# A change to a kernel

A Trainium2 kernel in raw Bass. Each change is traced through the code before it is run; then its result is given, and at the end why.

## The inputs

From the reference program:

~~~python
D_MODEL = 1024
BATCH = 1
SEQ = 512
DEPTH = 2
CONF_WIDTH = 512
CONF_KERNEL = 31
SC_WIDTH = 512
SC_KERNEL = 3
MLA_HEADS = 8
QK_NOPE = 64
QK_ROPE = 32
V_HEAD = 64
Q_LORA = 384
KV_LORA = 256
MLA_WIDTH = MLA_HEADS * V_HEAD
ROPE_THETA = 10000.0
Q_BLOCK = 128
N_BRANCH = 3
LN_EPS = 1e-5
RMS_EPS = 1e-6
DEEPNORM_ALPHA = (2 * DEPTH) ** 0.25
DEEPNORM_BETA = (8 * DEPTH) ** -0.25
ADA_SCALE = 0.5
IN_SIZES = (2 * CONF_WIDTH, CONF_WIDTH, 3 * SC_WIDTH, SC_WIDTH, Q_LORA, KV_LORA, QK_ROPE, MLA_WIDTH, N_BRANCH * D_MODEL)
D_IN = 2 * CONF_WIDTH + CONF_WIDTH + 3 * SC_WIDTH + SC_WIDTH + Q_LORA + KV_LORA + QK_ROPE + MLA_WIDTH + N_BRANCH * D_MODEL
CTX_LEN = 256
GRID_W = 64
N_MIXERS = 2
EXPAND = 2
D_INNER = EXPAND * D_MODEL
MLSTM_HEADS = 4
MLSTM_HEAD_DIM = D_INNER // MLSTM_HEADS
CHUNK = 64
CONV_K = 3
FOURIER_GROUPS = 8
FOURIER_GROUP_DIM = D_INNER // FOURIER_GROUPS
N_MLSTM_LAYERS = (DEPTH + 1) // 2
N_FOURIER_LAYERS = DEPTH // 2
EPS = 1e-6
H = MLSTM_HEADS
def setup_inputs(seed=0):
    out = dict(first_inputs(seed))
    for name, value in second_inputs(seed + 1).items():
        if name != "x":
            out[name + "_2"] = value
    return out
def setup_inputs(seed=0):
    import zlib
    import numpy as np
    out = dict(_drawn_inputs(seed))
    spreads = {}
    factors = {'b_ada': 8.0,
     'conv_a_w': 2.808,
     'conv_a_b': 8.0,
     'ln_a_g': 8.0,
     'ln_a_b': 8.0,
     'q_norm_g': 8.0,
     'kv_norm_g': 8.0,
     'w_uq': 8.0,
     'w_ukv': 4.372,
     'w_c_out': 4.558,
     'm_conv_b_2': 3.446,
     'm_b_i_2': 8.0}
    for name, (base, spread) in spreads.items():
        noise = np.random.default_rng([zlib.crc32(name.encode()), seed]).standard_normal(out[name].shape)
        drawn = base * np.exp(spread * noise) if base else spread * noise
        out[name] = __import__('jax').numpy.asarray(drawn.astype(out[name].dtype))
    for name, factor in factors.items():
        out[name] = (out[name] * factor).astype(out[name].dtype)
    return out
~~~

## The kernel

This version passes the check below. Parts that the changes do not touch are left out, as marked.

~~~python
from contextlib import ExitStack
import numpy as np
import concourse.bass as bass
from concourse import mybir
F32 = mybir.dt.float32
F32R = mybir.dt.float32r
I32 = mybir.dt.int32
ACT = mybir.ActivationFunctionType
ALU = mybir.AluOpType
AX = mybir.AxisListType.X
D = 1024
KT = D // 128
S = 512
L1 = 2
WA = 512
NA = WA // 128
TAPS_A, TAPS_B = 31, 3
HEADS, NOPE, ROPE, VH = 8, 64, 32, 64
# ... lines 19 to 22 left out
SM_SCALE = (NOPE + ROPE) ** -0.5
CTX = 256
SEQ = CTX + S
# ... lines 26 to 29 left out
DH = E2 // MH
# ... lines 31 to 33 left out
HP = S // 2 + 2
# ... lines 35 to 78 left out
def program(nc, io, known):
    ctx = ExitStack()
    with ctx:
# ... lines 82 to 88 left out
        KB = 1024
        R_H, R_U, R_W = 0, 16 * KB, 48 * KB
        R_ADA, R_L, R_B = 84 * KB, 92 * KB, 122 * KB
        R_T, R_Q, R_V, R_C = 138 * KB, 148 * KB, 180 * KB, 196 * KB
        T = 2 * KB
        x = at(R_H, [128, KT, S])
        uH, uL = at(R_U, [128, KT, S], F32R), at(R_U + 16 * KB, [128, KT, S], F32R)
# ... lines 96 to 117 left out
        a_gate, o_t = at(R_H, [128, NA, S]), at(R_H + 8 * KB, [128, NA, S])
        rope = at(R_C, [128, S])
        ident, mask, ones = (at(R_C + T + 512 * i, [128, 128]) for i in range(3))
# ... lines 121 to 135 left out
        banks = [ctx.enter_context(nc.psum_tensor(f"bank{i}", [128, 512], F32)) for i in range(8)]
        x_park = nc.dram_tensor("x_park", [KT, 128, S], F32, kind="Internal").ap()
        pe_done, act_done, dve_done = sem("pe_done"), sem("act_done"), sem("dve_done")
# ... lines 139 to 146 left out
        xcH, xcL = at(100 * KB, [128, NC, SEQ], F32R), at(112 * KB, [128, NC, SEQ], F32R)
# ... lines 148 to 155 left out
        c_acc = [at((182 + 3 * i) * KB, [128, SEQ]) for i in range(2)]
        gate_w = at(188 * KB, [128, 3 * NC, 128], F32R)
        c_sig = at(194 * KB, [128, SEQ])
# ... lines 159 to 163 left out
        xm_t = at(84 * KB, [128, NC, SEQ])
        y_a = at(84 * KB, [128, NC, S])
        vH, vL = at(96 * KB, [128, 6, DH], F32R), at(108 * KB, [128, 6, DH], F32R)
# ... lines 167 to 185 left out
        f_uH, f_uL = at(F0, [128, 2, S], F32R), at(F0 + 4 * KB, [128, 2, S], F32R)
        f_yH, f_yL = at(F0 + 8 * KB, [128, 4, 256], F32R), at(F0 + 12 * KB, [128, 4, 256], F32R)
# ... lines 188 to 204 left out
        AB = {key: BASE_A + i for i, key in enumerate(A_ORDER)}
        def B_Z(h): return BASE_B + PER_HEAD_B * h
        def B_W(h): return BASE_B + PER_HEAD_B * h + 8
# ... lines 208 to 213 stand in the diff
        P, A, Dn = cp.when, ca.when, cd.when
        def V(name, l=0, j=0, n=1):
            return vec[:, VEC[name, l] + j:VEC[name, l] + j + n]
# ... lines 217 to 228 left out
        UNITS = [(i, h) for i in range(4) for h in range(HEADS)]
# ... lines 230 to 235 left out
        def _(sp):
            sp.dma_start(c_in[:], io["c_cols"]).then_inc(consts_landed, 16)
            sp.dma_start(vec[:], io["vectors"]).then_inc(consts_landed, 16)
            sp.dma_start(ident[:], io["ident"]).then_inc(consts_landed, 16)
# ... lines 240 to 274 left out
        def _(act):
            split = [0]
            def split_to(n):
                while split[0] < min(n, NBLOCKS):
# ... lines 279 to 282 left out
                    act.activation(w_hi[b % RING][:], w_raw[b % RING][:], ACT.Copy).then_inc(weights_hi, 1)
# ... lines 284 to 294 left out
            act.activation(c_t[:], c_in[:], ACT.Tanh, scale=0.5).then_inc(act_done, a("c_tanh"))
# ... lines 296 to 302 left out
            def u_high(l, j):
# ... lines 304 to 306 left out
                act.activation(uH[:, j, :], tmp[U_TMP[j % 3]][:], ACT.Copy).then_inc(act_done, a(l, "uH", j))
            for l in range(L1):
# ... lines 309 to 336 left out
                act.activation(tmp[2][:], banks[2][:], ACT.Sqrt, bias=eps_rms[:], scale=1.0 / QL).then_inc(act_done, a(l, "q_std"))
# ... lines 338 to 340 left out
                for j in range(3):
                    act.wait_ge(dve_done, Dn(l, "qn", j))
                    act.activation(qnH[:, j, :], q_lat[:, j, :], ACT.Copy).then_inc(act_done, a(l, "qnH", j))
# ... lines 344 to 346 left out
                act.activation(tmp[0][:], banks[2][:], ACT.Sqrt, bias=eps_rms[:], scale=1.0 / KVL).then_inc(act_done, a(l, "kv_std"))
                for j in range(2):
                    act.wait_ge(dve_done, Dn(l, "kn", j))
                    act.activation(knH[:, j, :], kv_lat[:, j, :], ACT.Copy).then_inc(act_done, a(l, "knH", j))
# ... lines 351 to 359 left out
                unit = [0]
                def exp_unit():
# ... lines 362 to 367 left out
                    act.activation(prob[:, u % 2, 0:n], banks[3 + u % 2][:, 0:n], ACT.Exp, bias=nb[:, u % 2:u % 2 + 1],
                                   scale=SM_SCALE, accum_out=rs[:, u % 2:u % 2 + 1]).then_inc(act_done, a(l, "exp", u))
# ... lines 370 to 417 left out
                for j in range(NA):
                    def mid(j=j):
# ... lines 420 to 424 left out
                        act.activation(tmp[0][:], banks[j % 2][:], ACT.Tanh, scale=0.5).then_inc(act_done, a(l, "ag", j))
                        split_to(B_AG(l) + j + 1 + RING)
                    units(24 + j, mid)
                for j in range(NA):
# ... lines 429 to 433 left out
                    act.activation(tmp[0][:], banks[j % 2][:], ACT.Tanh, scale=0.5).then_inc(act_done, a(l, "cg", j))
# ... lines 435 to 438 left out
                    act.activation(cH[:, j, :], tmp[1][:], ACT.Copy, scale=0.5).then_inc(act_done, a(l, "cH", j))
# ... lines 440 to 458 left out
                act.activation(tmp[2][:], banks[3][:], ACT.Sqrt, bias=eps_ln[:], scale=1.0 / WA).then_inc(act_done, a(l, "a_std"))
                merge_gate(0, 1)
                for j in range(NA):
# ... lines 462 to 467 left out
                    act.activation(tmp[j % 2][:], a_acc[:, j, :], ACT.Tanh, scale=0.5).then_inc(act_done, a(l, "a_tanh", j))
                merge_gate(0, 2)
                for j in range(NA):
                    act.wait_ge(dve_done, Dn(l, "a_out", j))
                    act.activation(aH[:, j, :], a_acc[:, j, :], ACT.Copy, scale=0.25).then_inc(act_done, a(l, "aH", j))
                    if j:
                        merge_gate(1, j - 1)
                for q in range(4):
# ... lines 476 to 479 left out
                    for c in range(2):
# ... lines 481 to 485 left out
                        act.activation(mH[:, j, :], sig[3 * c][:], ACT.Copy, scale=0.5).then_inc(act_done, a(l, "mH", j))
# ... lines 487 to 508 left out
                act.activation(tmp[2][:], banks[3][:], ACT.Sqrt, bias=eps_ln[:], scale=1.0 / D).then_inc(act_done, a(l, "x_std"))
# ... lines 510 to 530 left out
            act.wait_ge(dve_done, Dn("n0", "uL", KT - 1))
# ... lines 532 to 534 left out
            def xm_evac(h, c):
# ... lines 536 to 540 left out
                if n >= 2:
                    act.wait_ge(xm_parked[c % 2], 16 * (n // 2))
                    act.wait_ge(dve_done, Dn("pads", *divmod(n - 2, NC)))
                    act.wait_ge(dve_done, Dn("xmL", *divmod(n - 2, NC)))
                act.activation(b[:, CTX:], banks[c % 2][:], ACT.Copy).then_inc(act_done, a("xm_l", h, c))
                act.activation(b[:, 0:CTX], banks[2 + c % 2][:, 0:CTX], ACT.Copy).then_inc(act_done, a("xm", h, c))
# ... lines 547 to 549 left out
                if n:
                    act.wait_ge(pe_done, P("gate_x", *divmod(n - 1, NC)))
                    act.wait_ge(dve_done, Dn("xmL", *divmod(n - 1, NC)))
                act.activation(xmH[:], b[:], ACT.Copy).then_inc(act_done, a("xmH", h, c))
# ... lines 554 to 565 stand in the diff
            xc_evac(0, 0)
            for c in (1, 2, 3):
                xm_evac(0, c)
                xc_evac(0, c)
            for h in range(MH):
                if h + 1 < MH:
                    xm_evac(h + 1, 0)
                for e in range(NC):
                    act.wait_ge(pe_done, P("q", h, e))
                    act.activation(qH[:, e, :], banks[e % 2][:], ACT.Copy).then_inc(act_done, a("qH", h, e))
                    if h or e:
                        act.wait_ge(pe_done, P("gate_q", *divmod(NC * h + e - 1, NC)))
                        act.wait_ge(dve_done, Dn("qcL", *divmod(NC * h + e - 1, NC)))
                    act.activation(qcH[:], banks[2 + e % 2][:, 0:CTX], ACT.Copy).then_inc(act_done, a("qcH", h, e))
                    if e % 2:
                        split_to(AB["q", h, e // 2] + 1 + RING)
                for e in range(NC):
                    act.wait_ge(pe_done, P("k", h, e))
                    act.activation(kH[:, e, CTX:], banks[e % 2][:], ACT.Copy, scale=DH ** -0.5).then_inc(act_done, a("kH", h, e))
                    act.activation(kH[:, e, 0:CTX], banks[2 + e % 2][:, 0:CTX], ACT.Copy, scale=DH ** -0.5).then_inc(act_done, a("kcH", h, e))
                    if e % 2:
                        split_to(AB["k", h, e // 2] + 1 + RING)
                for i in range(4):
# ... lines 589 to 595 left out
                    act.activation(xm_f[1][:, CTX:], banks[4][:], ACT.Copy).then_inc(act_done, a("s_l", h, i))
                    act.activation(xm_f[1][:, 0:CTX], banks[5][:, 0:CTX], ACT.Copy).then_inc(act_done, a("s", h, i))
# ... lines 598 to 607 left out
            for bank, lo, hi in ((banks[6], 0, CTX), (banks[7], CTX, SEQ)):
                act.activation(g_in[0:8, lo:hi], bank[64:72, 0:hi - lo], ACT.Copy).then_inc(act_done, a())
                act.activation(g_z[32:40, lo:hi], bank[96:104, 0:hi - lo], ACT.Copy).then_inc(act_done, a("g_low", lo))
# ... lines 611 to 615 left out
            act.activation(m_cols[:, :, 2:4, :], m_cols[:, :, 2:4, :], ACT.Exp, scale=-1.0).then_inc(act_done, a("guard"))
            def load_xm(h):
                for c in range(NC):
                    act.dma_start(xm_t[:, c, :], xm_park[h, c]).then_inc(xm_back, 16)
# ... lines 620 to 630 left out
            for h in range(MH):
                for c in range(NC):
                    if h:
                        act.wait_ge(dve_done, Dn("yL", h - 1, c))
                    act.dma_start(y_b[:, c, :], xc_park[h, c]).then_inc(xc_back, 16)
                for t in range(6):
# ... lines 637 to 643 stand in the diff
                    act.activation(g_row[:, k, 0:CTX], banks[2 + k][:, 0:CTX], ACT.Copy).then_inc(act_done, a("g_row", h, k))
                def weights_dir(i):
                    d0, d1 = CTX + 128 * i, CTX + 128 * (i + 1)
# ... lines 647 to 656 left out
                for i in range(4):
                    weights_dir(i)
                    act.wait_ge(pe_done, P("o", h, i))
                    act.wait_ge(dve_done, Dn("ya", *divmod(NC * h + i - 1, NC)) if h or i else Dn("m_cols"))
                    act.activation(t2[0][:], banks[0][:], ACT.Tanh, scale=0.5).then_inc(act_done, a("o", h, i))
                    split_to(B_Z(h) + 2 * i + 1 + RING)
                    act.wait_ge(pe_done, P("z", h, i))
                    act.activation(t2[1][:], banks[1][:], ACT.Tanh, scale=0.5).then_inc(act_done, a("z", h, i))
                    split_to(B_Z(h) + 2 * i + 2 + RING)
                    act.wait_ge(pe_done, P("p_t", h, i))
                    if h or i:
                        act.wait_ge(pe_done, P("pv", *divmod(4 * h + i - 1, 4)))
                    act.activation(ptH[:, 0:CTX], banks[2][:, 0:CTX], ACT.Copy).then_inc(act_done, a())
                    act.activation(ptH[:, CTX:], banks[3][:], ACT.Copy).then_inc(act_done, a("ptH", h, i))
# ... lines 671 to 674 left out
                for c in range(NC):
# ... lines 676 to 678 left out
                    act.activation(yH[:, c, :], t2[2 + c % 2][:], ACT.Copy, scale=0.25).then_inc(act_done, a("yH", h, c))
# ... lines 680 to 685 left out
            norm_squares(x, KT, S, ("n1",), ("x2", MH - 1))
            norm_high(uH, S, lambda j: ada[:, 4, j:j + 1], ("n1",))
            act.wait_ge(dve_done, Dn("n1", "uL", KT - 1))
            act.dma_start(d_raw[:], io["dft"]).then_inc(dft_landed, 16)
            act.wait_ge(dft_landed, 16)
            act.activation(dft1H[:].rearrange("p k c -> p (k c)"), d_raw[:, 0:512], ACT.Copy).then_inc(act_done, a())
            act.activation(dft2H[:].rearrange("p k c -> p (k c)"), d_raw[:, 512:], ACT.Copy).then_inc(act_done, a("dftH"))
            def fu_evac(g):
                for c in range(2):
                    act.wait_ge(pe_done, P("fu", g, c))
                    if g:
                        act.wait_ge(pe_done, P("st1", g - 1, 3))
                    act.activation(f_uH[:, c, :], banks[c][:], ACT.Copy).then_inc(act_done, a("f_uH", g, c))
                    split_to(B_FU(g) + c + 1 + RING)
            def fy_evac(g):
                for t in range(4):
# ... lines 702 to 708 stand in the diff
                    act.wait_ge(dve_done, Dn("f_sym", g - 1))
                act.activation(f_b[:], banks[5][:, 0:HP], ACT.Copy, scale=V("not_first")).then_inc(act_done, a("f_b", g))
                for c in range(2):
                    act.wait_ge(pe_done, P("fz", g, c))
                    if g:
                        act.wait_ge(dve_done, Dn("f_yL", g - 1, c))
                    act.activation(f_s[c][:], banks[c][:], ACT.Tanh, scale=0.5).then_inc(act_done, a("fz", g, c))
                    split_to(B_FZ(g) + c + 1 + RING)
                for c in range(2):
                    act.wait_ge(dve_done, Dn("fy", g, c))
                    act.activation(fyH[:, 2 * g + c, :], f_s[c][:], ACT.Copy, scale=0.5).then_inc(act_done, a("fyH", g, c))
# ... lines 720 to 736 left out
        def _(dve):
# ... lines 738 to 743 left out
            def low(dst, src, hi, *label):
                dve.tensor_tensor(dst, src, hi.bitcast(F32), ALU.subtract).then_inc(dve_done, d(*label))
            def twice_sigmoid_times(dst, tanh, by, *label):
                dve.scalar_tensor_tensor(dst, tanh, 1.0, by, ALU.add, ALU.mult).then_inc(dve_done, d(*label))
            def low_of(scale, dst, src, hi, *label):
                dve.scalar_tensor_tensor(dst, src, scale, hi.bitcast(F32), ALU.mult, ALU.subtract).then_inc(dve_done, d(*label))
            dve.memset(ones[:], 1.0).then_inc(dve_done, d())
            dve.memset(eps_ln[:], LN_EPS).then_inc(dve_done, d())
            dve.memset(eps_rms[:], RMS_EPS).then_inc(dve_done, d("consts"))
            dve.wait_ge(consts_landed, 64)
            dve.wait_ge(pos_landed, 16)
# ... lines 755 to 760 stand in the diff
            wd()
            dve.tensor_scalar(ang, ang, r_freq, None, ALU.mult).then_inc(dve_done, d())
            wd()
# ... lines 764 to 775 left out
            wa("c_tanh")
# ... lines 777 to 796 left out
            def ada_out(row, bias, first, n, at=0):
                dve.tensor_tensor(ada[:, row, first:first + n], banks[7][:, at + first:at + first + n],
                                  V("b_ada", bias, first, n), ALU.add).then_inc(dve_done, d())
# ... lines 800 to 826 left out
            for l in range(L1):
# ... lines 828 to 895 left out
                unit, conv = [0], [0]
# ... lines 897 to 908 left out
                def o_unit(u):
# ... lines 910 to 914 left out
                    if i and h == 0:
                        wp(l, "o_t", i - 1)
# ... lines 917 to 919 left out
                def o_turn(i):
                    wp(l, "o_t", i)
                    if l:
                        dve.wait_ge(x_parked, 16 * KT)
                    dve.tensor_copy(o_t[:, :, i * 128:(i + 1) * 128],
                                    banks[5][:].rearrange("p (c q) -> p c q", c=NA)).then_inc(dve_done, d(l, "o_t", i))
                def conv_a(n):
                    while n and conv[0] < conv_ready[0] * TAPS_A:
                        j, k = conv[0] // TAPS_A, conv[0] % TAPS_A
                        src = a_pad[:, j, k:k + S]
                        if k == 0:
                            wd()
                            dve.tensor_scalar(a_acc[:, j, :], src, V("conv_a_w", l, j * TAPS_A), V("conv_a_b", l, j),
                                              ALU.mult, ALU.add).then_inc(dve_done, d(l, "tap", j, 0))
                        else:
                            wd(l, "tap", j, k - 1)
                            dve.scalar_tensor_tensor(a_acc[:, j, :], src, V("conv_a_w", l, j * TAPS_A + k), a_acc[:, j, :],
# ... lines 937 to 939 left out
                def units(step, middle):
                    n = units_of(step)
                    for k in range(max(n, 1)):
                        if n:
                            max_unit()
                        if k == 0:
                            conv_a(CONV_RATE)
# ... lines 947 to 955 stand in the diff
                    units(2 * j, lambda: None)
                    def mid(j=j):
# ... lines 958 to 962 left out
                for j in range(NA):
                    units(8 + 4 * j, lambda: None)
                    def mid(j=j):
# ... lines 966 to 976 left out
                        w = lambda k: V("conv_b_w", l, TAPS_B * j + k)
# ... lines 978 to 1010 left out
                for j in range(NA):
# ... lines 1012 to 1015 left out
                    dve.tensor_tensor(tmp[1][:], tmp[0][:], o_t[:, j, :], ALU.mult).then_inc(dve_done, d(l, "c", j))
# ... lines 1017 to 1075 left out
            def norm_scales(row, g, label):
                dve.tensor_scalar(scale1[:, 0, :], ada[:, row, KT:2 * KT], 1.0, None, ALU.add).then_inc(dve_done, d())
                wd()
                dve.tensor_tensor(scale1[:, 1, :], scale1[:, 0, :], V("norm_g", 0, KT * g, KT), ALU.mult).then_inc(dve_done, d())
# ... lines 1080 to 1092 left out
            def norm_low(j, hi, lo, cols, shift, label):
                wa(*label, "uH", j)
                dve.scalar_tensor_tensor(lo[:, j, :], tmp[3 + j % 2][:, 0:cols], shift(j), hi[:, j, :].bitcast(F32),
                                         ALU.add, ALU.subtract).then_inc(dve_done, d(*label, "uL", j))
# ... lines 1097 to 1107 left out
            def xm_parts(h, c):
                wa("xmH", h, c)
                low(xmL[:], xm_f[c % 2][:], xmH[:], "xmL", h, c)
                if h or c:
                    wd("conv", *divmod(NC * h + c - 1, NC))
# ... lines 1113 to 1115 left out
            def conv(h, c):
                w = lambda k: V("m_conv_w", 0, 9 * (NC * h + c) + k)
                bias = V("m_conv_b", 0, NC * h + c)
                acc = c_acc[c % 2]
# ... lines 1120 to 1122 left out
                if n >= 2:
                    wa("xcH", *divmod(n - 2, NC))
# ... lines 1125 to 1133 left out
                        dve.scalar_tensor_tensor(out, src, w(k), out, ALU.mult, ALU.add).then_inc(dve_done, d())
                cd.also("conv", h, c)
            def xc_parts(h, c):
# ... lines 1137 to 1143 stand in the diff
                if h:
                    wp("gate_k", h - 1, NC - 1)
                wd()
# ... lines 1147 to 1161 left out
            for h in range(MH):
                if h + 1 < MH:
                    xm_parts(h + 1, 0)
                for e in range(NC):
                    wa("qH", h, e)
                    low(qL[:, e, :], banks[e % 2][:], qH[:, e, :], "qL", h, e)
                    wa("qcH", h, e)
                    low(qcL[:], banks[2 + e % 2][:, 0:CTX], qcH[:], "qcL", h, e)
# ... lines 1170 to 1227 left out
            def weigh(h, i):
# ... lines 1229 to 1246 left out
                if h or i:
                    wp("p_t", *divmod(4 * h + i - 1, 4))
# ... lines 1249 to 1253 left out
                    dve.scalar_tensor_tensor(p_sum[:, lo:hi], w_dir[:, 1, lo:hi], den[:, 1:2], p_sum[:, lo:hi], ALU.mult, ALU.add)\
                        .then_inc(dve_done, d())
                cd.also("p_sum", h, i)
# ... lines 1257 to 1263 stand in the diff
                    if i < 3:
                        wd()
                        diag(h, i + 1)
# ... lines 1267 to 1272 left out
                    twice_sigmoid_times(t2[1][:], t2[1][:], banks[1][:], "z_gate", h, i)
                    wd()
                    twice_sigmoid_times(y_a[:, i, :], t2[0][:], t2[1][:])
                    dve.scalar_tensor_tensor(y_b[:, i, :], y_b[:, i, :], V("m_skip", 0, n), t2[1][:], ALU.mult, ALU.mult)\
                        .then_inc(dve_done, d("ya", h, i))
                    wa("ptH", h, i)
                    low(ptL[:, 0:CTX], banks[2][:, 0:CTX], ptH[:, 0:CTX])
                    low(ptL[:, CTX:], banks[3][:], ptH[:, CTX:], "ptL", h, i)
# ... lines 1281 to 1293 left out
                for c in range(NC):
# ... lines 1295 to 1297 left out
                    dve.scalar_tensor_tensor(t, banks[4 + c % 2][:], V("m_ln_w", 0, NC * h + c), y_a[:, c, :], ALU.mult, ALU.mult)\
# ... lines 1299 to 1302 left out
                    low_of(0.25, yL[:, c, :], t, yH[:, c, :], "yL", h, c)
                for j in range(KT):
                    wp("out", h, j)
                    dve.scalar_tensor_tensor(x[:, j, :], banks[j % 2][:], ada[:, 2, 2 * KT + j:2 * KT + j + 1], x[:, j, :],
                                             ALU.mult, ALU.add).then_inc(dve_done, d("x2", h, j))
                wd()
            norm_scales(4, 1, "n1")
            norm_parts(x, uH, uL, S, lambda j: ada[:, 4, j:j + 1], ("n1",))
            wa("dftH")
            low(dft1L[:].rearrange("p k c -> p (k c)"), d_raw[:, 0:512], dft1H[:].rearrange("p k c -> p (k c)"))
            low(dft2L[:].rearrange("p k c -> p (k c)"), d_raw[:, 512:], dft2H[:].rearrange("p k c -> p (k c)"), "dftL")
            def fu_parts(g):
                for c in range(2):
                    wa("f_uH", g, c)
                    low(f_uL[:, c, :], banks[c][:], f_uH[:, c, :], "f_uL", g, c)
# ... lines 1318 to 1324 stand in the diff
                wd()
                dve.tensor_tensor(f_t[:, 0, 0:n], banks[4][:, 0:n], f_b[:, 0:n], ALU.subtract).then_inc(dve_done, d())
# ... lines 1327 to 1333 left out
                for c in range(2):
                    wa("fz", g, c)
                    twice_sigmoid_times(f_s[c][:], f_s[c][:], banks[c][:], "fz", g, c)
                    wd()
                    dve.tensor_tensor(f_s[c][:], f_s[c][:], f_t[:, c, :], ALU.mult).then_inc(dve_done, d("fy", g, c))
                for c in range(2):
                    wa("fyH", g, c)
                    low_of(0.5, fyL[:, 2 * g + c, :], f_s[c][:], fyH[:, 2 * g + c, :], "f_yL", g, c)
# ... lines 1342 to 1356 left out
            for j in range(KT):
                dve.scalar_tensor_tensor(x[:, j, :], x[:, j, :], V("norm_f", 0, j), f_rstd[:], ALU.mult, ALU.mult)\
                    .then_inc(dve_done, d("out", j))
        @block.tensor
        def _(pe):
            def product(out, wh, wl, xh, xl, start, stop):
                pe.matmul(out, wh, xh, start=start, stop=False)
                pe.matmul(out, wh, xl, start=False, stop=False)
                return pe.matmul(out, wl, xh, start=False, stop=stop)
# ... lines 1366 to 1368 left out
            def chunk(out, tiles, label, ends=()):
                for n, (b, s, xh, xl) in enumerate(tiles):
# ... lines 1371 to 1373 left out
                    mm = product(out, wh, wl, xh, xl, n == 0, n == len(tiles) - 1)
                    if b in ends and n + 1 < len(tiles) and tiles[n + 1][0] != b:
                        mm.then_inc(pe_done, p("block", b))
                mm.then_inc(pe_done, p(*label))
# ... lines 1378 to 1383 left out
            def first_chunks(out, b, labels, ready):
                for k in range(KT):
                    pe.wait_ge(dve_done, ready(k))
                    for n, bank in enumerate(out):
                        if k == 0:
                            pe.wait_ge(weights_lo, b + n + 1)
                        wh, wl = w_at(b + n, k)
                        mm = product(bank[:], wh, wl, uH[:, k, :], uL[:, k, :], k == 0, k == KT - 1)
                        if k == KT - 1:
                            mm.then_inc(pe_done, p(*labels[n]))
                            cp.also("block", b + n)
            def ada_columns(part, sums, taken):
                for which, acc in enumerate(sums):
                    for j in range(4):
                        o = 24 * which + 4 * part + j
                        mm = pe.matmul(banks[7][:, o:o + 1], acc[:, 128 * j:128 * (j + 1)], ones[:, 0:1], start=True, stop=True)
                mm.then_inc(taken, 1)
# ... lines 1401 to 1417 left out
            for l in range(L1):
# ... lines 1419 to 1459 left out
                for t in range(4):
                    pe.wait_ge(act_done, A(l, "v", t - 2) if t >= 2 else A(l, "k", 6 + t))
                    for k in range(2):
                        vh, vl = (w[(b + k) % RING][:].rearrange("p (h c) -> p h c", h=HEADS)[:, :, NOPE:] for w in (w_hi, w_lo))
                        xh, xl = knH[:, k, t * 128:(t + 1) * 128], knL[:, k, t * 128:(t + 1) * 128]
                        mm = product(banks[t % 2][:], xh, xl, vh, vl, k == 0, k == 1)
                    mm.then_inc(pe_done, p(l, "v", t))
                cp.also("block", b)
                cp.also("block", b + 1)
                unit = [0]
                def score_unit():
                    u = unit[0]
                    i, h = UNITS[u]
                    if u == 0:
                        pe.wait_ge(act_done, A(l, "v", 3))
                        pe.wait_ge(dve_done, Dn(l, "k_pe", HEADS - 1))
# ... lines 1476 to 1479 left out
                def pv_unit(u):
                    i, h = UNITS[u]
                    pe.wait_ge(act_done, A(l, "probs_t", u))
                    if u >= 2:
                        pe.wait_ge(dve_done, Dn(l, "o", u - 2))
                    for t in range(i + 1):
                        mm = pe.matmul(banks[6 if u % 2 else 2][:, 0:VH], prob_t[:, u % 2, t * 128:(t + 1) * 128],
                                       v_tok[:, t, h * VH:(h + 1) * VH], start=(t == 0), stop=(t == i))
                    mm.then_inc(pe_done, p(l, "pv", u))
                def turn_unit(u):
                    i, h = UNITS[u]
                    if u:
                        pe.wait_ge(act_done, A(l, "probs_t", u - 1))
                    pe.wait_ge(act_done, A(l, "exp", u))
                    for t in range(i + 1):
                        mm = pe.transpose(banks[5][:, t * 128:(t + 1) * 128], prob[:, u % 2, t * 128:(t + 1) * 128], ident[:])
# ... lines 1496 to 1502 stand in the diff
                def units(step, middle):
                    n = units_of(step)
                    for k in range(max(n, 1)):
                        if n:
                            score_unit()
                        if k == 0:
# ... lines 1509 to 1519 stand in the diff
                    def mid(j=j):
                        if j:
# ... lines 1522 to 1560 left out
                def merge(jj, k):
                    n = 3 * jj + k
                    b = B_Y(l) + 9 * (jj // 2) + 3 * (jj % 2) + k
                    pe.wait_ge(*((act_done, A(l, "mg", *divmod(n - 2, 3))) if n >= 2 else (dve_done, Dn(l, "csilu_", 2 + n))))
# ... lines 1565 to 1579 left out
                for q in range(4):
# ... lines 1581 to 1584 left out
                    for c in range(2):
                        jj = 2 * q + c
                        for k in range(3):
                            n = 3 * jj + k
                            if n == 0:
# ... lines 1590 to 1592 left out
                                pe.wait_ge(act_done, A(l, "probs_t", 31))
                                pe.wait_ge(dve_done, Dn(l, "o_t", 3))
                            if n >= 5:
                                pe.wait_ge(dve_done, Dn(l, "gy", *divmod(n - 5, 3)))
# ... lines 1597 to 1621 left out
            pe.wait_ge(dve_done, Dn("nc", "uL", KT - 1))
            def pair(b, slots, lat, con, bank, label, free, end):
# ... lines 1624 to 1626 left out
                for n, s in enumerate(slots):
# ... lines 1628 to 1630 left out
                    mm = product(banks[2 + bank][:, 0:CTX], wh, wl, *con(n), first, last)
                mm.then_inc(pe_done, p(*label))
                if end:
                    cp.also("block", b)
            def gate(kt, lat, con, label, free):
# ... lines 1636 to 1639 left out
                for n in range(2):
                    pe.matmul(banks[7][:], w, lat[n], start=(first and n == 0), stop=(last and n == 1))
                    mm = pe.matmul(banks[6][:, 0:CTX], w, con[n], start=(first and n == 0), stop=(last and n == 1))
                mm.then_inc(pe_done, p(*label))
# ... lines 1644 to 1681 left out
            for h in range(MH):
# ... lines 1683 to 1685 left out
                for e in range(NC):
                    if e >= 2:
                        free = [(dve_done, Dn("qcL", h, e - 2))]
                    elif e == 0:
                        free = [(dve_done, Dn("xcL", h, NC - 1)), (act_done, A("xm", h + 1, 0) if h + 1 < MH else A("xm", h, 2))]
# ... lines 1691 to 1702 left out
                for i in range(4):
                    if h or i:
                        pe.wait_ge(act_done, A("s", *divmod(4 * h + i - 1, 4)))
                    for k in range(NC):
                        qh, ql = qH[:, k, 128 * i:128 * (i + 1)], qL[:, k, 128 * i:128 * (i + 1)]
                        product(banks[4][:], qh, ql, kH[:, k, CTX:], kL[:, k, CTX:], k == 0, k == NC - 1)
                        mm = product(banks[5][:, 0:CTX], qh, ql, kH[:, k, 0:CTX], kL[:, k, 0:CTX], k == 0, k == NC - 1)
                    mm.then_inc(pe_done, p("scores", h, i))
# ... lines 1711 to 1718 left out
            for i in range(4):
                for k, rows in enumerate(g_M + g_m):
                    o = 32 * i + 8 * k
                    mm = pe.transpose(banks[0][:, o:o + 8], rows[0:8, CTX + 128 * i:CTX + 128 * (i + 1)], ident[0:8, 0:8])
            mm.then_inc(pe_done, p("cols"))
# ... lines 1724 to 1737 stand in the diff
                    one_hot = ident[32 * k:32 * k + 8, r:r + 1].to_broadcast([8, 128])
                    rows = g_G[32 * k:32 * k + 8, :]
                    if h:
                        pe.wait_ge(dve_done, Dn("h_y", h - 1, NC - 1))
                    pe.matmul(banks[4 + k][:], one_hot, rows[:, CTX:], start=True, stop=True)
                    pe.matmul(banks[2 + k][:, 0:CTX], one_hot, rows[:, 0:CTX], start=True, stop=True).then_inc(pe_done, p("g_row", h, k))
                for i in range(4):
# ... lines 1745 to 1753 stand in the diff
                        pe.wait_ge(dve_done, Dn("ptL", h, i - 1))
                    else:
                        pe.wait_ge(act_done, A("g_row", h, 1))
                    for t in range(6):
                        bank, o = (banks[2], t) if t < 2 else (banks[3], t - 2)
                        mm = pe.transpose(bank[:, 128 * o:128 * (o + 1)], p_sum[:, 128 * t:128 * (t + 1)], ident[:])
                    mm.then_inc(pe_done, p("p_t", h, i))
# ... lines 1761 to 1763 left out
                    for t in range(6):
                        mm = product(banks[4 + i % 2][:], ptH[:, 128 * t:128 * (t + 1)], ptL[:, 128 * t:128 * (t + 1)],
                                     vH[:, t, :], vL[:, t, :], t == 0, t == 5)
                    mm.then_inc(pe_done, p("pv", h, i))
                for c in range(NC):
                    pe.wait_ge(dve_done, Dn("h_y", h, c - 2) if c >= 2 else Dn("h_n", h, 3))
                    for i in range(4):
                        mm = pe.transpose(banks[4 + c % 2][:, 128 * i:128 * (i + 1)], h_c[:, i, 128 * c:128 * (c + 1)], ident[:])
                    mm.then_inc(pe_done, p("h_t", h, c))
                pe.wait_ge(dve_done, Dn("yL", h, NC - 1))
                for j in range(KT):
                    pe.wait_ge(dve_done, Dn("x2", h, j - 2) if j >= 2 else Dn("z_gate", h, 3))
                    b = B_W(h) + j // 2
# ... lines 1777 to 1795 stand in the diff
                pe.wait_ge(dve_done, Dn("f_yYL", g, 3))
                if g:
                    pe.wait_ge(dve_done, Dn("f_sym", g - 1))
                for bank, part, table in ((4, 0, 0), (5, 1, 4), (6, 1, 0)):
                    for t in range(4):
                        mm = product(banks[bank][:, 0:HP], f_yH[:, t, 128 * part:128 * (part + 1)], f_yL[:, t, 128 * part:128 * (part + 1)],
                                     dft2H[:, table + t, :], dft2L[:, table + t, :], t == 0, t == 3)
                mm.then_inc(pe_done, p("st2", g))
            def fz(g):
                for c in range(2):
                    pe.wait_ge(dve_done, Dn("f_uL", min(g + 1, FG - 1), c))
# ... lines 1807 to 1813 stand in the diff
                if g + 1 < FG:
                    fu(g + 1)
                st2(g)
                fz(g)
                if g + 1 < FG:
                    st1(g + 1)
            pe.wait_ge(dve_done, Dn("f_yL", FG - 1, 1))
# ... lines 1821 to 1884 left out
    put("m_conv_w", 0, taps(g["m_conv_w_2"][0].reshape(9, E2)))
# ... lines 1886 to 1986 left out
~~~

## The check

Each version is built for the chip and then run in the instruction-level simulator with its race detector on. The run must end, and the outputs must be finite and agree with the reference within bounds. A version can fail by a data race, a semaphore race, a deadlock, NaN or inf, wrong values, a read of memory that it has not written, or a refusal by the build. The simulator fills memory that was never written with NaN and refuses most reads of bytes that still belong to an earlier tile. The race detector takes semaphore waits and drains, with what follows from them, as order. Queue order serves between TensorE's matmuls and transposes, except in the row-tile case below; on another engine it does not order a compute instruction's write after an earlier compute instruction's read, whatever the distance. It also counts as data races, when nothing orders them, two engines on one PSUM bank and 32-partition quadrant, reads included; two matmuls from different row tiles of one tiling mode into one bank and quadrant; and two Pool instructions in which different Q7 cores both read or both write the same 16 partitions, the cores being counted from each operand's start partition. A wait on an engine's compute instruction covers its earlier compute instructions. Most reads of SBUF or PSUM bytes last written under another tensor's name are refused, padding included.

## Change 1, to the kernel above

~~~diff
--- before.py
+++ after.py
@@ -208,6 +208,8 @@
         def B_FU(g): return BASE_F + (4 * g - 2 if g else 0)
         def B_FZ(g): return BASE_F + 4 * g + (4 if g + 1 < FG else 2)
         B_FO = BASE_F + 4 * FG
+        F_BANK = (2, 3, 7)
+        V_BANK = (6, 7, 0, 1, 6, 7)
         GQ, GK, GV = 0, NC, 2 * NC
         cp, ca, cd = (Count(known and known[i]) for i in range(3))
         p, a, d = cp.mark, ca.mark, cd.mark
@@ -554,12 +556,12 @@
                 xms[0] += 1
             def xc_evac(h, c):
                 act.wait_ge(dve_done, Dn("conv", h, c))
-                act.activation(c_sig[:], c_acc[c % 2][:], ACT.Tanh, scale=0.5).then_inc(act_done, a("c_tanh", h, c))
+                act.activation(c_sig[:], c_acc[c % 2][:], ACT.Tanh).then_inc(act_done, a("c_tanh", h, c))
                 act.wait_ge(dve_done, Dn("xc", h, c))
                 act.dma_start(xc_park[h, c], c_acc[c % 2][:, CTX:]).then_inc(xc_parked[c % 2], 16)
                 if h:
                     act.wait_ge(pe_done, P("k", h - 1, NC - 1))
-                act.activation(xcH[:, c, :], c_acc[c % 2][:], ACT.Copy, scale=0.5).then_inc(act_done, a("xcH", h, c))
+                act.activation(xcH[:, c, :], c_acc[c % 2][:], ACT.Copy).then_inc(act_done, a("xcH", h, c))
             xm_evac(0, 0)
             act.wait_ge(dve_done, Dn("gate_w", 0))
             split_to(AB["gates", 0] + 1 + RING - 1)
@@ -637,7 +639,7 @@
                     act.wait_ge(pe_done, P("v_t", h, t))
                     if h and t == 0:
                         act.wait_ge(pe_done, P("pv", h - 1, 3))
-                    act.activation(vH[:, t, :], banks[t % 2][:], ACT.Copy).then_inc(act_done, a("vH", h, t))
+                    act.activation(vH[:, t, :], banks[V_BANK[t]][:], ACT.Copy).then_inc(act_done, a("vH", h, t))
                 for k in range(2):
                     act.wait_ge(pe_done, P("g_row", h, k))
                     act.activation(g_row[:, k, CTX:], banks[4 + k][:], ACT.Copy).then_inc(act_done, a())
@@ -702,7 +704,7 @@
                     act.wait_ge(pe_done, P("st1", g, t))
                     if g:
                         act.wait_ge(pe_done, P("st2", g - 1))
-                    act.activation(f_yH[:, t, :], banks[2 + t % 2][:, 0:256], ACT.Copy).then_inc(act_done, a("f_yH", g, t))
+                    act.activation(f_yH[:, t, :], banks[F_BANK[t % 3]][:, 0:256], ACT.Copy).then_inc(act_done, a("f_yH", g, t))
             def fz_evac(g):
                 act.wait_ge(pe_done, P("st2", g))
                 if g:
@@ -755,6 +757,8 @@
             for l in range(L1):
                 for name, n in (("conv_a_w", NA * TAPS_A), ("conv_b_w", NA * TAPS_B)):
                     dve.tensor_scalar(V(name, l, 0, n), V(name, l, 0, n), 0.5, None, ALU.mult).then_inc(dve_done, d())
+            for name, n, by in (("m_conv_w", 16 * 9, 0.5), ("m_conv_b", 16, 0.5), ("m_skip", 16, 2.0)):
+                dve.tensor_scalar(V(name, 0, 0, n), V(name, 0, 0, n), by, None, ALU.mult).then_inc(dve_done, d())
             ang, turn = tmp[1][64:128, :], tmp[2][64:128, :]
             r_freq, r_phase, r_quarter, r_sign = (V("rope", 0, i)[64:128, :] for i in range(4))
             dve.tensor_copy(ang, tmp[0][64:128, :].bitcast(I32)).then_inc(dve_done, d())
@@ -947,9 +951,9 @@
                             products(B_A(l) + step + 1)
                             middle()
                         if n and unit[0]:
+                            if unit[0] > 1 and unit[0] % HEADS == 1:
+                                o_turn(unit[0] // HEADS - 1)
                             o_unit(unit[0] - 1)
-                            if unit[0] % HEADS == 0:
-                                o_turn(unit[0] // HEADS - 1)
                         if n:
                             unit[0] += 1
                 for j in range(NA):
@@ -1137,7 +1141,7 @@
                 wa("c_tanh", h, c)
                 twice_sigmoid_times(c_acc[c % 2][:], c_sig[:], c_acc[c % 2][:], "xc", h, c)
                 wa("xcH", h, c)
-                low_of(0.5, xcL[:, c, :], c_acc[c % 2][:], xcH[:, c, :], "xcL", h, c)
+                low(xcL[:, c, :], c_acc[c % 2][:], xcH[:, c, :], "xcL", h, c)
             def spread_gates(h):
                 b = AB["gates", h]
                 dve.wait_ge(weights_lo, b + 1)
@@ -1257,7 +1261,7 @@
             for h in range(MH):
                 for t in range(6):
                     wa("vH", h, t)
-                    low(vL[:, t, :], banks[t % 2][:], vH[:, t, :], "vL", h, t)
+                    low(vL[:, t, :], banks[V_BANK[t]][:], vH[:, t, :], "vL", h, t)
                 diag(h, 0)
                 for i in range(4):
                     weigh(h, i)
@@ -1318,7 +1322,7 @@
             def fy_parts(g):
                 for t in range(4):
                     wa("f_yH", g, t)
-                    low(f_yL[:, t, :], banks[2 + t % 2][:, 0:256], f_yH[:, t, :], "f_yYL", g, t)
+                    low(f_yL[:, t, :], banks[F_BANK[t % 3]][:, 0:256], f_yH[:, t, :], "f_yYL", g, t)
             def fz_parts(g):
                 wa("f_b", g)
                 n = HP - 1
@@ -1496,7 +1500,7 @@
                     mm.then_inc(pe_done, p(l, "probs_t", u))
                 def turn_outputs(i):
                     pe.wait_ge(dve_done, Dn(l, "o", 8 * i + 7))
-                    pe.wait_ge(act_done, A(l, "probs_t", 8 * i + 7))
+                    pe.wait_ge(act_done, A(l, "probs_t", min(8 * i + 8, 31)))
                     for c in range(NA):
                         mm = pe.transpose(banks[5][:, c * 128:(c + 1) * 128], o_rows[:, c * 128:(c + 1) * 128], ident[:])
                     mm.then_inc(pe_done, p(l, "o_t", i))
@@ -1509,11 +1513,13 @@
                             middle()
                         if n:
                             u = unit[0]
+                            tile_done = u > 1 and u % HEADS == 1
+                            if tile_done:
+                                turn_outputs(u // HEADS - 1)
                             if u:
                                 pv_unit(u - 1)
-                                if u % HEADS == 0:
-                                    turn_outputs(u // HEADS - 1)
-                                    pe.wait_ge(dve_done, Dn(l, "o_t", u // HEADS - 1))
+                            if tile_done:
+                                pe.wait_ge(dve_done, Dn(l, "o_t", u // HEADS - 1))
                             turn_unit(u)
                             unit[0] += 1
                 for j in range(NA):
@@ -1724,14 +1730,14 @@
             for h in range(MH):
                 pe.wait_ge(xm_back, 16 * NC * (h + 1))
                 for t in range(6):
-                    if t >= 2:
-                        pe.wait_ge(dve_done, Dn("vL", h, t - 2))
+                    if t >= 4:
+                        pe.wait_ge(dve_done, Dn("vL", h, t - 4))
                     elif h:
-                        pe.wait_ge(dve_done, Dn("x2", h - 1, KT - 2 + t))
+                        pe.wait_ge(dve_done, Dn("x2", h - 1, KT - 2 + t % 2))
                     else:
                         pe.wait_ge(dve_done, Dn("m_cols"))
                     for c in range(NC):
-                        mm = pe.transpose(banks[t % 2][:, 128 * c:128 * (c + 1)], xm_t[:, c, 128 * t:128 * (t + 1)], ident[:])
+                        mm = pe.transpose(banks[V_BANK[t]][:, 128 * c:128 * (c + 1)], xm_t[:, c, 128 * t:128 * (t + 1)], ident[:])
                     mm.then_inc(pe_done, p("v_t", h, t))
                 for k in range(2):
                     r = 32 * k + 4 * k + h
@@ -1745,9 +1751,9 @@
                     if i:
                         pe.wait_ge(act_done, A("o", h, i - 1))
                     else:
-                        pe.wait_ge(dve_done, Dn("vL", h, 4))
+                        pe.wait_ge(dve_done, Dn("vL", h, 2))
                     u_chunk(banks[0], B_Z(h) + 2 * i, ("o", h, i))
-                    pe.wait_ge(dve_done, Dn("z_gate", h, i - 1) if i else Dn("vL", h, 5))
+                    pe.wait_ge(dve_done, Dn("z_gate", h, i - 1) if i else Dn("vL", h, 3))
                     u_chunk(banks[1], B_Z(h) + 2 * i + 1, ("z", h, i))
                     pe.wait_ge(dve_done, Dn("p_sum", h, i))
                     if i:
@@ -1777,19 +1783,17 @@
                     chunk(banks[j % 2][:], [(b, 4 * (j % 2) + c, yH[:, c, :], yL[:, c, :]) for c in range(NC)], ("out", h, j),
                           (b,) if j % 2 else ())
             norm_sums(KT, S, ("n1",))
-            pe.wait_ge(dve_done, Dn("n1", "uL", KT - 1))
             def fu(g):
                 for c in range(2):
-                    if g:
-                        pe.wait_ge(dve_done, Dn("fz", g - 2, c) if g >= 2 else Dn("f_uL", 0, c))
+                    pe.wait_ge(dve_done, Dn("fz", g - 2, c) if g >= 2 else Dn("f_uL", 0, c))
                     u_chunk(banks[c], B_FU(g) + c, ("fu", g, c))
             def st1(g):
                 pe.wait_ge(dve_done, Dn("f_uL", g, 1))
                 for t in range(4):
-                    if g or t >= 2:
-                        pe.wait_ge(dve_done, Dn("f_yYL", *divmod(4 * g + t - 2, 4)))
+                    if g or t >= 3:
+                        pe.wait_ge(dve_done, Dn("f_yYL", g, 0) if t == 3 else Dn("f_yYL", g - 1, 3 if t == 0 else t))
                     for k in range(2):
-                        mm = product(banks[2 + t % 2][:, 0:256], f_uH[:, k, 128 * t:128 * (t + 1)], f_uL[:, k, 128 * t:128 * (t + 1)],
+                        mm = product(banks[F_BANK[t % 3]][:, 0:256], f_uH[:, k, 128 * t:128 * (t + 1)], f_uL[:, k, 128 * t:128 * (t + 1)],
                                      dft1H[:, k, :], dft1L[:, k, :], k == 0, k == 1)
                     mm.then_inc(pe_done, p("st1", g, t))
             def st2(g):
@@ -1807,7 +1811,7 @@
                     if g + 1 == FG:
                         pe.wait_ge(dve_done, Dn("fz", g - 1, c))
                     u_chunk(banks[c], B_FZ(g) + c, ("fz", g, c))
-            fu(0)
+            first_chunks(banks[0:2], B_FU(0), [("fu", 0, c) for c in range(2)], lambda k: Dn("n1", "uL", k))
             pe.wait_ge(dve_done, Dn("dftL"))
             st1(0)
             for g in range(FG):
~~~

### Trace

1. Hunks in diff order.
 - New tuples `F_BANK = (2, 3, 7)` and `V_BANK = (6, 7, 0, 1, 6, 7)`.
 - ACT `xc_evac`: Tanh and the `xcH` copy lose their 0.5 scales.
 - ACT `vH` reads `V_BANK[t]`; `f_yH` reads `F_BANK[t % 3]`.
 - DVE scales `m_conv_w` (144 columns) and `m_conv_b` (16) by 0.5, `m_skip` (16) by 2.
 - DVE `units`: `o_turn` moves from step u=8i+8 to 8i+9, ahead of `o_unit`.
 - DVE `xcL` uses `low`; `vL` and `f_yYL` read the new banks.
 - PE `turn_outputs` waits `min(8 * i + 8, 31)`; PE `units` is reordered to match.
 - PE `v_t`: new banks and waits; `o`/`z` first waits become `vL` 2 and 3.
 - PE `fu(0)` becomes `first_chunks` and the `uL` KT-1 wait goes; `st1` uses three banks.

2. Does the scaling keep the values? Formerly c_acc = x, c_sig = tanh(x/2), and `twice_sigmoid_times` gave (tanh+1)·x = 2·silu(x), which the 0.5 copies halved. Now every tap `w(k)` and the bias are halved, so c_acc = x/2, `ACT.Tanh` without a scale gives tanh(x/2), and (tanh+1)·x/2 = silu(x). `xcH` copies that, and `low` subtracts the same `xcH`: hi+lo = silu(x), as before.
 - `xc_park` held 2·silu and now holds silu. Its reader is `act.dma_start(y_b[:, c, :], xc_park[h, c])`, then `y_b * V("m_skip", 0, n)`; m_skip is doubled, so the product is unchanged.

3. Are the scaled columns complete and ordered? h and c run 0..3, so `9 * (NC * h + c) + k` spans 0..143, and bias and skip 0..15. The operations are in place on `vec`, after `dve.wait_ge(consts_landed, 64)`, which covers the vec DMA. The next instructions include `wd()`, long before `conv`. The form is that of the adjoining `conv_a_w` line with a float immediate, legal on VectorE in SBUF. The printed ACT reads of `vec`, such as `V("not_first")`, are other columns. Closed.

4. The attention reorder, first tile. UNITS is i-major, so tile 0 is units 0..7. Step u=8 on PE: score(8), pv(7), then `turn_unit(8)`, which writes bank 5. Step u=9: score(9), `turn_outputs(0)`, pv(8), wait `o_t` 0, turn(9).
 - Does `turn_outputs(0)` overwrite bank 5 while ACT still reads the transposed probabilities of unit 8? It waits `A(l, "probs_t", min(8, 31))`, which is unit 8's copy. Closed by that changed wait.
 - Does it see all of o_rows? It waits `Dn(l, "o", 7)`; DVE runs `o_unit(7)` at its step 8, after pv(7). Yes.
 - Does `o_unit(8)` overwrite o_rows during the transposes? DVE runs `o_turn(0)` first, which does `wp(l, "o_t", 0)`; `o_unit` at h=0 also waits `wp(l, "o_t", i - 1)`.
 - Does turn(9) overwrite bank 5 under DVE's read? PE keeps `pe.wait_ge(dve_done, Dn(l, "o_t", 0))` before `turn_unit(u)`. pv(8) goes to bank 2, another bank.

5. Is there a cycle? At u=9 PE waits for ACT's probs_t(8) in `turn_outputs`, one line before pv(8), which waits for the same label anyway; turn(8) is already issued. DVE at step 9 runs `max_unit` (score(9) is issued earlier on PE), the middle, and then `o_turn(0)`, whose PE producer needs only o(7) and probs_t(8). PE then does pv(8), which waits o(6), and the o_t wait, which DVE meets before `o_unit(8)`. No cycle.
 - Middle trip u=17: tile 1, o(15), probs_t(16). u=25: tile 2, o(23), probs_t(24). Tile 3 is outside `units`; its call line is left out, and its wait is clamped to 31, the last unit, equal to the old value 8·3+7. PE and DVE use the same condition on `unit[0]`. Closed.

6. `v_t`, h=0. Banks by t: 6, 7, 0, 1, 6, 7. t=0..3 wait `m_cols`. Banks 6 and 7 last held gate sums, read by ACT into `g_in` and `g_z`; those rows feed the gate rows that PE transposes as "cols" and DVE turns into `m_cols`, so the reads precede it by data (the intermediate lines are left out). t=4 waits `vL(0,0)` for bank 6; t=5 waits `vL(0,1)` for bank 7. DVE's `vL` waits `vH`, so ACT's read is covered too.
 - h=1..3: t=0 and 2 wait `x2(h-1, 6)`, t=1 and 3 wait `x2(h-1, 7)`. x2 reads `banks[j % 2]`, so bank 0 (t=2) is freed by j=6 and bank 1 (t=3) by j=7. Bank 6 was last read by `vL(h-1,4)`, bank 7 by `vL(h-1,5)`, earlier on DVE than x2. The printed PE work of the head loop uses banks 0 to 5 otherwise.

7. `o` and `z` first trips. Bank 0 was last v_t 2, waited as `Dn("vL", h, 2)`; bank 1 was v_t 3, waited as `Dn("vL", h, 3)`. Does dropping vL 4 and 5 expose something? `pv` reads vL after `ptL`, which DVE issues after all `vL`. `y_a` shares 84 KB with `xm_t`: DVE writes it only after `wa("vH", h, 5)`, which follows v_t 5. `g_row` goes to banks 2..5 with its own waits for h>0, and m_cols before it for h=0. Closed.

8. `st1`. t=0,1,2,3 uses banks 2,3,7,2. g=0: t=3 waits `f_yYL(0,0)`, the reader of bank 2. g≥1: t=0 waits `f_yYL(g-1,3)` (bank 2's last reader), t=1 waits (g-1,1) for bank 3, t=2 waits (g-1,2) for bank 7. Each DVE read follows ACT's `f_yH` on the same bank. `st2` uses banks 4, 5, 6, so bank 7 is not shared there. Bank 7's earlier holder, `vL(3,5)`, precedes the n1 norm on DVE. Tile 3 can be waited on without a cycle because f_yYL(g,0) needs only st1(g,0).

9. `first_chunks(banks[0:2], B_FU(0), ...)`. k=0..7 waits `Dn("n1", "uL", k)`; uL k follows ACT's uH k through `wa`. Each bank has its own group, `k == 0` start and `k == KT - 1` stop, interleaved between banks 0 and 1 only, which the Trainium skill allows since the bit clear covers only the output's bank. The labels `("fu", 0, c)` and `("block", b + n)` are still marked, in c order.
 - Are banks 0 and 1 free? The last readers are x2(3,6) and x2(3,7), earlier on DVE than uL 0. Norm statistics are printed in banks 2 and 3 for other norms (`banks[3]` for x_std); the n1 banks are in left-out lines.
 - Now block BASE_F+1 must be ready before fu(0,0) ends. The ring holds at least two blocks (`w_hi[(b + k) % RING]` for k in 0,1 are both live), and splitting runs RING ahead of each evacuation (`+ 1 + RING`). The last split call before it is left out; nothing printed makes block BASE_F+1 depend on fu(0,0).
 - `fu(g)` is now called with g≥1 only: g=1 waits `f_uL(0, c)`, g≥2 waits `fz(g-2, c)`. Same as before.

10. Weighing. Every moved bank has a wait on its last reader, and the rescaling balances. The riskiest new access is `turn_outputs` writing bank 5 after `turn_unit(8)`; the line `A(l, "probs_t", min(8 * i + 8, 31))` closes it. Residual doubt lies in the left-out n1 norm banks and the last weight split ahead of `first_chunks`. The forecast is a pass.

Verdict before the run: it passes the check (chance of passing: 87 in 100).

### Result

The version passed the check.

## Why change 1 passed

A near version failed with a data race:

~~~text
PsumBankConflict: PSUM bank conflict (core 0): PE WRITE(bank5) and the earlier Activation READ(bank5) both use PSUM bank 5, partitions 0-31, and nothing orders them: the earlier instruction is Activation instruction #126 and engine PE is only synchronized with Activation instructions through #123.
Prior Instruction I-1561 : ACT Activation wait:S[pe_done]>=63 out=[dt.float32@t71_196608_119_set:[[1024, 128], [1, 256]]] in=[dt.float32@bank5_set:[[512, 128], [1, 256]], 0, 1, 0] func=ActivationFunctionType.Copy  update:S[act_done]++1
[cut]
~~~

From that version to this one:

~~~diff
--- before.py
+++ after.py
@@ -1501,5 +1501,5 @@
                 def turn_outputs(i):
                     pe.wait_ge(dve_done, Dn(l, "o", 8 * i + 7))
-                    pe.wait_ge(act_done, A(l, "probs_t", 8 * i + 7))
+                    pe.wait_ge(act_done, A(l, "probs_t", min(8 * i + 8, 31)))
                     for c in range(NA):
                         mm = pe.transpose(banks[5][:, c * 128:(c + 1) * 128], o_rows[:, c * 128:(c + 1) * 128], ident[:])
~~~

The easiest place to break was bank 5 after the output turn moved one unit later. At step u=8, PE now runs `turn_unit(8)`, which transposes into bank 5, and ACT copies that bank out under the label `probs_t` 8. At u=9, `turn_outputs(0)` writes bank 5 again. Its wait on `Dn(l, "o", 7)` covers only the units of tile 0, so the ACT wait has to reach unit 8: `A(l, "probs_t", min(8 * i + 8, 31))`. The clamp keeps the last tile at unit 31, the final unit.

The near version differs only there: it waits `8 * i + 7`. Its message names a PE write to bank 5 against an ACT Copy reading bank 5 over 256 columns, with PE synchronized only through Activation instruction #123 while the reader is #126. A 256-column copy fits a unit of tile 1 (i = 1, two blocks of 128), so it is likely unit 8's copy against `turn_outputs(0)`; the message prints no unit number.

The deciding rule, that two engines on one bank and quadrant must be ordered, is stated by the check and by the Trainium skill's PSUM page.

On a chip. No chip run of this version is shown, and a pass in the simulator leaves that open.

The trace in hindsight. The forecast was right. Step 4 decided it: it asked whether `turn_outputs(0)` overwrites bank 5 under unit 8's copy and closed it with the changed wait, the very line whose older form raced. Recounted, the trips u=9, 17 and 25 need units 8, 16 and 24, as steps 4 and 5 say. No step's conclusion is false, but step 8's "needs only st1(g,0)" is too short: for g ≥ 1 ACT's `f_yH` also waits for `P("st2", g - 1)`, which PE issues before `st1(g)`, so there is still no cycle. Step 6 rested partly on left-out lines for the gate-sum reads before `m_cols`, and step 9 on left-out lines for the n1 norm's banks and the last weight split; the pass settles both doubts for the simulator.

To carry over. When a write to a shared PSUM bank moves one unit later in a software pipeline, check that its wait on the reading engine moves forward by that unit too, and that the index is clamped at the last unit.
